# A change to a kernel

A Trainium2 kernel in raw Bass. Each change is traced through the code before it is run; then its result is given, and at the end why.

## The inputs

From the reference program:

~~~python
D_MODEL = 1024
BATCH = 1
SEQ = 256
DEPTH = 1
HEAD_DIM = 64
FOX_HEADS = 8
DIFF_HEADS = 4
FOX_WIDTH = FOX_HEADS * HEAD_DIM
DIFF_WIDTH = DIFF_HEADS * 2 * HEAD_DIM
MIX_WIDTH = FOX_WIDTH + DIFF_WIDTH
IN_WIDTH = 3 * FOX_WIDTH + FOX_HEADS + 3 * DIFF_WIDTH
D_FF = ((8 * D_MODEL // 3 + 255) // 256) * 256
BLOCK_Q = 128
EPS = 1e-6
PLE_DIM = 256
SGU_CHUNK = 128
SGU_GROUPS = 8
SGU_WIDTH = D_MODEL
SGU_GROUP_DIM = SGU_WIDTH // SGU_GROUPS
ATT_HEADS = 16
ATT_WIDTH = ATT_HEADS * HEAD_DIM
MOBA_BLOCK = 256
MOBA_TOPK = 3
Q_CHUNK = 64
REL_BUCKETS = 32
REL_MAX_DIST = 1024
D_FF_2 = 4 * D_MODEL
SPLITS = (SGU_WIDTH, SGU_WIDTH, ATT_WIDTH, ATT_WIDTH, ATT_WIDTH, D_MODEL, D_MODEL)
IN_COLS = sum(SPLITS)
_gather_blocks = jax.vmap(jax.vmap(lambda blocks, idx: blocks[idx]))
_drawn_inputs = setup_inputs
def setup_inputs(seed=0):
    out = dict(first_inputs(seed))
    for name, value in second_inputs(seed + 1).items():
        if name != "x":
            out[name + "_2"] = value
    return out
def setup_inputs(seed=0):
    import zlib
    import numpy as np
    out = dict(_drawn_inputs(seed))
    spreads = {}
    factors = {'ln1_g': 8.0,
     'ln2_g': 8.0,
     'b_f': 8.0,
     'fox_qk_g': 8.0,
     'diff_qk_g': 8.0,
     'diff_lam': 3.128,
     'diff_norm_g': 25.732,
     'ln_v_g_2': 41.912,
     'ln_v_b_2': 64.0,
     'norm_ple_g_2': 200.0,
     'norm_mix_g_2': 8.0,
     'b_sgu_spatial_2': 8.0,
     'rel_bias_2': 27.093,
     'norm_ffn_g_2': 8.0,
     'p_2': 8.0,
     'w_ple_gate_2': 8.0,
     'w_ple_proj_2': 8.0}
    for name, (base, spread) in spreads.items():
        noise = np.random.default_rng([zlib.crc32(name.encode()), seed]).standard_normal(out[name].shape)
        drawn = base * np.exp(spread * noise) if base else spread * noise
        out[name] = __import__('jax').numpy.asarray(drawn.astype(out[name].dtype))
    for name, factor in factors.items():
        out[name] = (out[name] * factor).astype(out[name].dtype)
    return out
~~~

## The kernel

This version passes the check below. Parts that the changes do not touch are left out, as marked.

~~~python
from contextlib import ExitStack
from math import exp as _exp
import numpy as np
import concourse.bass as bass
from concourse import mybir
F32 = mybir.dt.float32
F32R = mybir.dt.float32r
ALU = mybir.AluOpType
ACT = mybir.ActivationFunctionType
AX = mybir.AxisListType.X
P = 128
D = 1024
S = 256
TB = S // P
KC = D // P
HD = 64
FOX, DIFF, MOBA = 8, 4, 16
GATE = HD + FOX
W = 512
DFF = 2816
DFF2 = 4096
EPS = 1e-6
MASKED = -1e30
BUCKETS = 32
LAM_INIT = 0.8 - 0.6 * _exp(0.0)
SKEW = 384
RAW, SPL = 5, 3
STAGE = 19820
C_ID, C_MASK, C_ALIBI, C_HOT = 0, 128, 384, 1408
C_ALL = C_HOT + SKEW
V_LN1, V_B1, V_LN2, V_MIX, V_FFN, V_PLE, V_BS, V_QK, V_DN = 0, 8, 24, 32, 40, 48, 56, 64, 68
V_ALL = 69
V_EARLY = V_LN2
V_C = V_ALL + 3
PAIRS = FOX // 2 + DIFF + MOBA // 2
FOX_P, DIFF_P = FOX // 2, DIFF
BETWEEN = {"fox": (2, 1, 2, 1, 2), 1: (2, 1, 2, 1, 1), 2: (3, 1, 1, 0, 1), 3: (2, 0, 2, 0, 1),
           "diff": (2, 0, 1, 0, 1), 7: (1, 0, 1, 0, 2),
           "moba": (2, 0, 1, 0, 1), 8: (2, 0, 1, 0, 0), 15: (2, 1, 1, 1, 1)}
def kind_of(u):
    return "fox" if u < FOX_P else "diff" if u < FOX_P + DIFF_P else "moba"
def plan():
    tiles, slabs, order = [], [], []
    def tile(name, n, chunks, operand, width=W):
        tiles.append(dict(name=name, n=n, K=chunks, operand=operand, width=width))
        return len(tiles) - 1
    def slab(T, weight, col, k0, chunks=4, width=W):
        s = len(slabs)
        slabs.append(dict(weight=weight, row=k0 * P, chunks=chunks, col=col, cols=width))
        return [("piece", dict(T=T, k=k0 + j, slab=s, off=j * width, first=j == 0, last=j == chunks - 1))
                for j in range(chunks)]
    def whole(name, n, weight, col, operand, width=W):
        T = tile(name, n, KC, operand, width)
        return slab(T, weight, col, 0, 4, width) + slab(T, weight, col, 4, 4, width) + [("evac", T)]
    def long(name, n, weight, operand, chunks):
        T = tile(name, n, chunks, operand)
        out = []
        for k0 in range(0, chunks, 4):
            out += slab(T, weight, n * W, k0, min(4, chunks - k0))
        return out + [("evac", T)]
    def halves(name, weight, col, operand, ahead, between, after=()):
        Ts = [tile(name, n, KC, operand) for n in range(2)]
        out = slab(Ts[0], weight, col, 0) + ahead + slab(Ts[1], weight, col + W, 0) + between
        for n, T in enumerate(Ts):
            out += slab(T, weight, col + n * W, 4) + [("evac", T)] + (after[n] if after else [])
        return out
    def insert(items, *at):
        out = list(items)
        for pos, steps in sorted(at, reverse=True, key=lambda x: x[0]):
            out[pos:pos] = steps
        return out
    def attention(us, filler, late=()):
        filler = list(filler)
        def fill(n):
            out = []
            while n > 0 and filler:
                it = filler.pop(0)
                out.append(it)
                n -= it[0] in ("piece", "ada")
            while filler and filler[0][0] not in ("piece", "ada"):
                out.append(filler.pop(0))
            return out
        out = []
        for u in us:
            moba, c = kind_of(u) == "moba", BETWEEN.get(u, BETWEEN[kind_of(u)])
            if u != us[-1]:
                out += [("scores", u + 1)]
            if moba and u != us[0]:
                out += [("back", u - 1)]
            out += fill(c[0]) + [("probsT", (u, 0))] + fill(c[1])
            if u + 2 <= us[-1]:
                out += [("heads", u + 2)]
            out += fill(c[2])
            if kind_of(u) != "diff":
                out += [("probsT", (u, 1))] + fill(c[3])
            out += [("values", u)] + fill(c[4])
        late = filler + list(late)
        if moba:
            out += late[:3] + [("back", us[-1])]
            late = late[3:]
        return out + late
    def turns(kind, n, pairs):
        return [("turn", (kind, n, h)) for h in pairs]
    def parts(kind, n, pairs):
        return [("part", (kind, n, h)) for h in pairs]
    ada = [("ada", j) for j in range(3 * KC)]
    fox = [tile("fox", n, KC, "h") for n in range(2)]
    def column(j):
        return [("col", j), ("part0", j)]
    def rows(j):
        return [("chunk", j), ("rows", j)]
    early = [("split", None)]
    order += [("cond", 0), ("chunk", 0), ("sums0", 0), ("norm", 0), ("rows", 0), ("early", 0), *early, ("xT", 0), *column(0)]
    order += [*rows(1), ("xT", 1), *early, *column(1)]
    for j in range(KC):
        slabs.append(dict(weight="w_in", row=j * P, chunks=1, col=0, cols=2 * W))
        pair = [("piece", dict(T=fox[n], k=j, slab=j, off=n * W, first=n == 0, last=n == 1)) for n in range(2)]
        if j < KC - 2:
            order += [pair[0], *rows(j + 2), pair[1], ("xT", j + 2), *column(j + 2), *early]
            order += {KC - 4: [("setup", 0)], KC - 3: early + [("relbias", 0)]}.get(j, [])
        elif j == KC - 2:
            order += [pair[0], *early, ("vectors", 0)]
            second = pair[1]
        else:
            order += [pair[0], ("evac", fox[0]), second, pair[1], ("evac", fox[1])]
    order += early + [("fgate", 0), ("unit", 0), ("logf", 0), ("unit", 1)]
    now = whole("fox", 2, "w_in", 2 * W, "h")
    order += insert(now, (4, early), (5, [("cum", 0)]), (6, [("heads", 0)]))
    tail = []
    for n in range(3):
        tail += whole("diff", n, "w_in", 3 * W + FOX + n * W, "h")
    tail = insert(tail, (11, [("unit", 2)]), (20, [("unit", 3)]), (23, ada[8:10]))
    wo = [tile("w_out", n, KC, "mix") for n in range(2)]
    fill = slab(wo[0], "w_out", 0, 0) + slab(wo[1], "w_out", W, 0)
    tail += insert(fill, *[(j, [ada[10 + j]]) for j in range(8)])
    order += [("scores", 0), ("heads", 1), ("lam", 0)] + tail[:3]
    tail = tail[3:]
    order += attention(list(range(FOX_P + DIFF_P)), tail, ada[18:20] + [("grow", 0)])
    order += [("diffnorm", 0)] + ada[20:21] + turns("diff", 0, (0, 1)) + ada[21:22]
    order += slab(wo[0], "w_out", 0, 4) + [("evac", wo[0])]
# ... lines 141 to 146 left out
        now = whole("gate", n, "w_gate", n * W, "h", width) + whole("up", n, "w_up", n * W, "h", width)
# ... lines 148 to 180 left out
        now = whole("ff1", n, "w_ff1_2", n * W, "h")
# ... lines 182 to 207 left out
TILES, SLABS, ORDER, TURNS = plan()
assert [p["slab"] for kind, p in ORDER if kind == "piece" and p["first"]] == list(range(len(SLABS)))
LAST_SLAB = {p["T"]: p["slab"] for kind, p in ORDER if kind == "piece"}
STREAM = [it for it in ORDER if it[0] in ("split", "ada", "chunk")]
STREAM_AT = {it: n for n, it in enumerate(STREAM)}
def transfers(it):
    return 2 if it[0] == "chunk" else 1
def spread(ap, n):
    return bass.AP(tensor=ap.tensor, offset=ap.offset, ap=[list(d) for d in ap.ap] + [[0, n]])
def backwards(ap):
    d = [list(x) for x in ap.ap]
    step, n = d[-1]
    return bass.AP(tensor=ap.tensor, offset=ap.offset + step * (n - 1), ap=d[:-1] + [[-step, n]])
def twice(ap):
    d = [list(d) for d in ap.ap]
    return bass.AP(tensor=ap.tensor, offset=ap.offset, ap=[d[0], [0, TB], d[1]])
def slabs_before(step, operand):
    n = 0
    for it in ORDER:
        if it == step:
            return n
        if it[0] == "piece" and it[1]["last"] and TILES[it[1]["T"]]["operand"] == operand:
            n = it[1]["slab"] + 1
    raise ValueError(step)
def turned_head(u, i):
    k = kind_of(u)
    if k == "fox":
        return 2 * u + i
    if k == "diff":
        return FOX + u - FOX_P
    return FOX + DIFF + 2 * (u - FOX_P - DIFF_P) + i
def pair_of_turned(j):
    if j < FOX:
        return j // 2
    if j < FOX + DIFF:
        return FOX_P + j - FOX
    return FOX_P + DIFF_P + (j - FOX - DIFF) // 2
def build(nc, A, out):
    ctx = ExitStack()
    with ctx:
        def sem(name):
            return ctx.enter_context(nc.semaphore(name))
        def sb(name, shape, dt=F32, where=None):
            return (where or ctx).enter_context(nc.sbuf_tensor(name, shape, dt))
        PS = ctx.enter_context(nc.psum_tensor("PS", [P, 8, W], F32))
        skew = nc.dram_tensor("skew_dram", [MOBA, SKEW], F32, kind="Internal")
# ... lines 254 to 261 left out
        aff1 = sb("aff1", [P, 2, S], F32, gg)
        gg.close()
        alibi = sb("alibi", [P, DIFF, 2 * P], F32, g)
        AB = sb("AB", [P, 4, KC], F32, g)
# ... lines 266 to 280 left out
        vec = sb("vec", [V_ALL, P], F32, gg)
        crow = sb("crow", [KC, P], F32, gg)
        lamb = sb("lamb", [P, 4, HD], F32, gg)
        lprod = sb("lprod", [P, 2, HD], F32, gg)
        cond = sb("cond", [P, 2, KC], F32, gg)
        hot = sb("hot", [BUCKETS + 1, SKEW], F32, gg)
        table = sb("table", [BUCKETS + 1, MOBA], F32, gg)
        relrow = sb("relrow", [MOBA, SKEW], F32, gg)
        gg.close()
        gg = ExitStack()
        _ = sb("setup_space", [P, 1472], F32, gg)
        xn1 = sb("xn1", [P, TB, D], F32, gg)
        gg.close()
        gg = ExitStack()
        _ = sb("relrow_space", [P, 1024], F32, gg)
# ... lines 296 to 335 left out
        _ = sb("stage_space", [P, STAGE])
# ... lines 337 to 342 left out
        con = sb("con", [P, C_ALIBI])
        identr = sb("identr", [P, P], F32R)
        col = sb("col", [P, V_C + KC])
        cond32 = sb("cond32", [P, KC, 32])
        sel = sb("sel", [P, 1])
        lam = sb("lam", [P, 6])
# ... lines 349 to 356 left out
        ident = con[:, C_ID:C_ID + P]
# ... lines 358 to 366 left out
        cond_in = sem("cond_in")
# ... lines 368 to 370 left out
        first_done = sem("first_done")
# ... lines 372 to 375 left out
        rows_ps = sem("rows_ps")
        row_in = sem("row_in")
# ... lines 378 to 380 left out
        aff_made = sem("aff_made")
# ... lines 382 to 388 left out
        vec_ps = sem("vec_ps")
        col_made = sem("col_made")
# ... lines 391 to 393 left out
        rel_ps = sem("rel_ps")
        rel_row = sem("rel_row")
# ... lines 396 to 410 left out
        xn_dve = sem("xn_dve")
# ... lines 412 to 488 left out
        pool_step = sem("pool_step")
        def slab_view(t, slot, s):
            m = SLABS[s]
            return t[:, slot, 0:m["chunks"] * m["cols"]]
        def home(s):
            return (s // 2 % SPL, s % 2) if s < KC else ((s - KC // 2) % SPL, 0)
        def split_view(t, s):
            slot, half = home(s)
            return t[:, slot, half * 2 * W:half * 2 * W + SLABS[s]["chunks"] * SLABS[s]["cols"]]
        def slabs_under(s):
            slot, half = home(s)
            under = [e for e in range(s) if home(e)[0] == slot and (e >= KC or s >= KC or home(e)[1] == half)]
            return under[-1] + 1 if under else 0
        def landed(eng, it):
            n = STREAM_AT[it]
            eng.wait_ge(raw_in[n % RAW], 16 * sum(transfers(STREAM[m]) for m in range(n % RAW, n + 1, RAW)))
            return n % RAW
        def bank0(T):
            return 2 * (T % 2)
        def tile_ps(T):
            return PS[:, bank0(T):bank0(T) + TB, 0:TILES[T]["width"]]
        def complete(eng, T):
            if T == 0:
                eng.wait_ge(first_done, 1)
            else:
                eng.wait_ge(gemm_done, LAST_SLAB[T] + 1)
        def by_rows(T):
            return TILES[T]["name"] in ("w_out", "ple") and TILES[T]["n"] == 1
        def rows_complete(eng, T, t):
            if by_rows(T) and t == 0:
                eng.wait_ge(rows_done, 1 if TILES[T]["name"] == "w_out" else 2)
            else:
                complete(eng, T)
        def tile_readers(T):
            name, n = TILES[T]["name"], TILES[T]["n"]
            if name in ("fox", "diff"):
                j = n + (0 if name == "fox" else 3)
                return [(tok_in, j + 1)] + ([(sq_in, n + 1 + (0 if name == "fox" else 2))] if n < 2 else [])
            if name in ("q", "k", "vatt"):
                return [(tok2_in, 2 * ("q", "k", "vatt").index(name) + n + 1)]
            if name in ("w_out2", "ff2"):
                return [(x_done, 2 * ((4 if name == "w_out2" else 6) + n + 1))]
            if name in ("w_out", "down"):
                return [(scaled, 2 * ((0 if name == "w_out" else 2) + n + 1))]
            s, before = {"gate": (r_in, 0), "up": (hid_in, 0), "v": (v_in, 0), "u": (u_in, 0), "ga": (ga_th, 0),
                         "gb": (gb_in, 0), "ff1": (relu_in, 0), "ple_proj": (pp_in, 0), "ple": (ple_th, 0)}[name]
            return [(s, before + n + 1)]
        def turn_bank(q):
            return 4 + (q % 4 if q >= 2 else q % 2)
        def chunk_bank(j):
            return 6 + j % 2
        def row_of(j):
            return mod[:, 0, j % 2 * 256:(j % 2 + 1) * 256]
        def turn_of(key):
# ... lines 543 to 555 left out
        def is_affine(key):
            return key[0] == "norm" and key[1] == 1
        def affine(key):
            h = 2 * (key[2] % 2)
            return affb[:, h:h + 2, :]
        def gain_of(key, c):
            kind, n, h = key
            if kind == "norm" and n >= 2:
                v = (V_MIX, V_FFN, V_PLE)[n - 2] + 2 * h + c
                return col[:, v:v + 1]
            if kind == "diff":
                return col[:, V_ALL + 2:V_ALL + 3]
            return 0.5 if kind == "merge" else None
        def heads_of(u):
            k = kind_of(u)
            if k == "moba":
                c = (u - FOX_P - DIFF_P) * P
                return tok2[:, 0, :, c:c + P], tok2[:, 1, :, c:c + P], 0.125, 1.0, (tok2_in, 4)
            j = 0 if k == "fox" else 3
            c = (u if k == "fox" else u - FOX_P) * P
            gq, gk = (V_ALL, V_QK + 1) if k == "fox" else (V_ALL + 1, V_QK + 3)
            return (tok1[:, j, :, c:c + P], tok1[:, j + 1, :, c:c + P],
                    col[:, gq:gq + 1], col[:, gk:gk + 1], (qk_ready, 2 if k == "fox" else 4))
        def scores_sb(u):
            return (sc2 if kind_of(u) == "moba" else sc1)[:, u % 2]
        def probs_T(u):
            return pt2 if kind_of(u) == "moba" else pt1
        def heads_bank(u):
            return 7 if kind_of(u) == "moba" else 4
        def probs_bank(u, n):
            return (4, 6)[n] if kind_of(u) == "moba" else 6
        def grow_bank(i):
            return (5, 6)[i]
        def squares_of(n, t, h):
            if n in (3, 4):
                return mod[:, t, :]
            return (None, xnb, xnb, None, None, fin)[n][:, t, h * W:(h + 1) * W]
        NSETUP = 6
        NROWS = 10
        QB = ((0, P), (P, 3 * P))
        block = ctx.enter_context(nc.Block())
        @block.sync
        def _(sp):
            sp.dma_start(crow[:, :], A["c"].rearrange("a (r q) -> (a r) q", q=P)).then_inc(cond_in, 16)
            sp.dma_start(con[:, C_ID:C_ID + P], A["constants"][:, C_ID:C_ID + P]).then_inc(cond_in, 16)
            for n, it in enumerate(STREAM):
                if it == ("chunk", 0):
                    sp.dma_start(x[:, :, :], A["x"][0].rearrange("(t p) d -> p t d", p=P)).then_inc(x_in, 16)
                elif it == ("split", 4):
                    for name, v in (("ln2_g", V_LN2), ("norm_mix_g_2", V_MIX), ("norm_ffn_g_2", V_FFN),
                                    ("norm_ple_g_2", V_PLE)):
                        sp.dma_start(vec[v:v + KC, :], A[name].rearrange("a (r q) -> (a r) q", q=P)).then_inc(vec_in, 16)
                    sp.dma_start(vec[V_BS:V_BS + KC, :], A["b_sgu_spatial_2"][0]).then_inc(vec_in, 16)
                elif it == ("split", 3):
                    for name, r in (("fox_qk_g", V_QK), ("diff_qk_g", V_QK + 2)):
                        for h in range(2):
                            sp.dma_start(vec[r:r + 2, h * HD:(h + 1) * HD], A[name][0]).then_inc(vec_in, 16)
                    sp.dma_start(vec[V_DN:V_DN + 1, :], A["diff_norm_g"]).then_inc(vec_in, 16)
                elif it == ("split", 2):
                    for r in (0, HD):
                        sp.dma_start(wfg[:, :, r:r + FOX], A["w_in"][0, :, 3 * W:3 * W + FOX].rearrange("(c p) h -> p c h", p=P)
                                     ).then_inc(gate_w_in, 16)
                if n >= RAW:
                    kind, i = STREAM[n - RAW]
                    if kind == "ada":
                        sp.wait_ge(ada_used, i - KC + 1)
                    elif kind == "chunk":
                        sp.wait_ge(rows_ps, i + 1)
                    else:
                        sp.wait_ge(lo_made, i + 1)
                if it[0] == "chunk":
                    dst = raw[:, n % RAW, :].rearrange("p (k a c) -> p k a c", k=KC, a=2)
                    for a in range(2):
                        c = a * D + it[1] * P
                        sp.dma_start(dst[:, :, a, :], A["w_ada"][0, :, c:c + P].rearrange("(k p) c -> p k c", p=P)
                                     ).then_inc(raw_in[n % RAW], 16)
                    continue
                if it[0] == "ada":
                    pack, k = divmod(it[1], KC)
                    w, dst = A["w_ada"], raw[:, n % RAW, :]
                    src = w[0, k * P:(k + 1) * P, pack * 4 * W:(pack + 1) * 4 * W]
                else:
                    m = SLABS[it[1]]
                    src = A[m["weight"]][0, m["row"]:m["row"] + m["chunks"] * P,
                                         m["col"]:m["col"] + m["cols"]].rearrange("(c p) n -> p c n", p=P)
                    dst = slab_view(raw, n % RAW, it[1]).rearrange("p (c n) -> p c n", c=m["chunks"])
                sp.dma_start(dst, src).then_inc(raw_in[n % RAW], 16)
            for n in range(2 * TB):
                t, h = divmod(n, 2)
                sp.wait_ge(out_made, n + 1)
                sp.dma_start(out[0, t * P:(t + 1) * P, h * W:(h + 1) * W], fin[:, t, h * W:(h + 1) * W]
                             ).then_inc(out_done, 16)
            sp.wait_ge(out_done, 16 * 2 * TB)
        @block.tensor
        def _(pe):
            reader = {}
            def take(*banks):
                for b in banks:
                    for s, v in reader.pop(b, ()):
                        pe.wait_ge(s, v)
            def products(out_ap, pairs):
                for n, (a, b) in enumerate(pairs):
                    last = pe.matmul(out_ap, a, b, start=(n == 0), stop=(n == len(pairs) - 1))
                return last
            def operand_ready(T, k):
                name = TILES[T]["operand"]
                if name == "mix":
                    if k < 4:
                        pe.wait_ge(mix_lo, k + 1)
                    else:
                        pe.wait_ge(turn_lo, TURNS[("diff", 0, (k - 4) // 2)] + 1)
                elif TILES[T]["name"] in ("fox", "diff"):
                    pe.wait_ge(part_lo, k + 1)
                elif name == "p":
                    pe.wait_ge(p_lo, 1)
                elif name == "hid":
                    kind = "hid" if TILES[T]["K"] == DFF // P else "hid2"
                    pe.wait_ge(turn_lo, TURNS[(kind, k // 4, k % 4 // 2)] + 1)
                else:
                    tn = TILES[T]["name"]
                    key = {"gate": ("norm", 1), "up": ("norm", 1),
                           "w_out2": ("merge",), "ff1": ("norm", 3), "ple": ("norm", 4)}.get(tn, ("norm", 2))
                    key = ("merge", k // 4, k % 4 // 2) if key == ("merge",) else (*key, k // 2)
                    pe.wait_ge(turn_lo, TURNS[key] + 1)
            def operand(T, k, t):
                name = TILES[T]["operand"]
                big = hidT1 if TILES[T]["K"] == DFF // P else hidT2
                src = {"h": hT, "mix": mixT, "p": pT, "hid": big}[name]
                return src[:, 0, k, t * P:(t + 1) * P], src[:, 1, k, t * P:(t + 1) * P]
            for it in ORDER:
                kind, i = it
                if kind == "piece":
                    T, k, s, off = i["T"], i["k"], i["slab"], i["off"]
                    width = TILES[T]["width"]
                    if i["first"]:
                        pe.wait_ge(hi_made, s + 1)
                        pe.wait_ge(lo_made, s + 1)
                    if k == 0 and T >= 2:
                        for ready in tile_readers(T - 2):
                            pe.wait_ge(*ready)
                    operand_ready(T, k)
                    def product(k, off, t):
                        wh = split_view(whi, s)[:, off:off + width]
                        wl = split_view(wlo, s)[:, off:off + width]
                        ah, al = operand(T, k, t)
                        o = PS[:, bank0(T) + t, 0:width]
                        end = k == TILES[T]["K"] - 1
                        pe.matmul(o, ah, wh, start=(k == 0), stop=False)
                        pe.matmul(o, ah, wl, start=False, stop=False)
                        return pe.matmul(o, al, wh, start=False, stop=end)
# ... lines 706 to 718 left out
                        last = product(k, off, t)
                    if i["last"]:
                        last.then_inc(gemm_done, 1)
                    elif (T, k) == (0, KC - 1):
                        last.then_inc(first_done, 1)
                elif kind == "cond":
                    pe.wait_ge(cond_in, 32)
                    pe.transpose(PS[:, 5, 0:KC], crow[:, :], ident[0:KC, 0:KC]).then_inc(c_ps, 1)
                    reader[5] = [(c_col, 1)]
                elif kind == "early":
                    pe.wait_ge(early_in, 32)
                    take(5)
                    pe.transpose(PS[:, 5, 0:V_EARLY], vec[0:V_EARLY, :], ident[0:V_EARLY, 0:V_EARLY]).then_inc(early_ps, 1)
                    reader[5] = [(early_col, 1)]
                elif kind == "rows":
                    if i == 0:
                        pe.wait_ge(cond_made, 1)
                    slot = landed(pe, ("chunk", i))
                    b = 4 + i % 2
                    take(b)
                    for k in range(KC):
                        r = 32 * (k % 4)
                        last = pe.matmul(PS[r:r + 32, b, 0:256], cond32[:, k, :], raw[:, slot, k * 256:(k + 1) * 256],
                                         start=k < 4, stop=k >= 4)
                    last.then_inc(rows_ps, 1)
                    reader[b] = [(row_in, i + 1)]
                elif kind == "xT":
                    b = chunk_bank(i)
                    take(b)
                    pe.wait_ge(xn_act, 1)
                    pe.wait_ge(xn_dve, 1)
                    for t in range(TB):
                        pe.transpose(PS[:, b, t * P:(t + 1) * P], xn1[:, t, i * P:(i + 1) * P], ident)
                    reader[b] = [(aff_made, i + 1)]
                elif kind == "col":
                    pe.wait_ge(row_in, i + 1)
                    if i == 0:
                        pe.wait_ge(sel_made, 1)
                    for a in range(2):
                        last = pe.matmul(PS[:, chunk_bank(i), S + a:S + a + 1], row_of(i)[:, a * P:(a + 1) * P], sel[:, :],
                                         start=True, stop=True)
                    last.then_inc(col_ps, 1)
                elif kind == "vectors":
                    pe.wait_ge(vec_in, 16 * NROWS)
                    take(5)
                    pe.transpose(PS[:, 5, 0:V_ALL], vec[:, :], ident[0:V_ALL, 0:V_ALL]).then_inc(vec_ps, 1)
                    reader[5] = [(col_made, 1)]
                elif kind == "relbias":
                    pe.wait_ge(table_set, 1)
                    pe.wait_ge(setup_in, 16 * NSETUP)
                    take(4)
                    pe.matmul(PS[0:MOBA, 4, 0:SKEW], table[:, :], hot[:, :], start=True, stop=True).then_inc(rel_ps, 1)
                    reader[4] = [(rel_row, 1)]
                elif kind == "ada":
                    pack, k = divmod(i, KC)
                    slot = landed(pe, it)
# ... lines 775 to 948 left out
        @block.scalar
        def _(act):
            own = 0
            act.dma_start(vec[V_LN1:V_LN1 + KC, :], A["ln1_g"].rearrange("a (r q) -> (a r) q", q=P)).then_inc(early_in, 16)
            act.dma_start(vec[V_B1:V_B1 + 2 * KC, :], A["b_ada"][:, 0:2 * D].rearrange("a (r q) -> (a r) q", q=P)
                          ).then_inc(early_in, 16)
            def squares(n, h):
                if n == 1:
                    act.wait_ge(rel_out, 16)
                if n in (3, 4):
                    act.wait_ge(sums_made, 4 * (n - 1) + 2 * h)
                for t in range(TB):
                    act.wait_ge(x_done, 2 * (2 * n - 2 + h) + t + 1)
                    act.activation(squares_of(n, t, h), x[:, t, h * W:(h + 1) * W], ACT.Square,
                                   accum_out=nss[:, n, t, h:h + 1]).then_inc(sums_made, 1)
            for it in ORDER:
                kind, i = it
                if kind == "split":
                    slot = landed(act, it)
                    if slabs_under(i):
                        act.wait_ge(gemm_done, slabs_under(i))
                    act.activation(split_view(whi, i), slab_view(raw, slot, i), ACT.Copy).then_inc(hi_made, 1)
                elif kind == "sums0":
                    act.wait_ge(x_in, 16)
                    act.activation(xn1[:, 0, :], x[:, 0, :], ACT.Square, accum_out=nss[:, 0, 0, 0:1]).then_inc(sums0_made, 1)
                elif kind == "rows":
                    act.wait_ge(rows_ps, i + 1)
                    if i >= 2:
                        act.wait_ge(col_ps, i - 1)
                    act.activation(row_of(i), PS[:, 4 + i % 2, 0:256], ACT.Copy).then_inc(row_in, 1)
                elif kind == "part0":
                    act.wait_ge(aff_made, i + 1)
                    act.activation(hT[:, 0, i, :], aff1[:, i % 2, :], ACT.Copy).then_inc(part_hi, 1)
                elif kind == "cond":
                    act.wait_ge(c_col, 1)
                    act.activation(cond[:, 0, :], col[:, V_C:V_C + KC], ACT.Tanh, scale=0.5).then_inc(cond_th, 1)
                elif kind == "setup":
                    act.wait_ge(zeroed, 1)
                    act.wait_ge(gate_w_in, 32)
                    act.activation(wfgs[:, 0], wfg[:, :, :], ACT.Copy).then_inc(wfg_hi, 1)
                elif kind == "lam":
                    act.wait_ge(lam_dot, 1)
                    act.activation(lam[:, 2:4], lam[:, 0:2], ACT.Exp).then_inc(lam_exp, 1)
                elif kind == "grow":
                    act.wait_ge(g_ps, i + 1)
# ... lines 994 to 998 left out
                elif kind == "norm" and i < 2:
                    act.wait_ge(norm_rs, i + 1)
                    act.activation((xn1, xnb)[i][:, 0, :], x[:, 0, :], ACT.Copy, scale=nrs[:, i, 0:1]).then_inc(xn_act, 1)
                elif kind == "part" or kind == "turn" and not is_affine(i):
                    q = TURNS[i]
# ... lines 1004 to 1008 left out
                    if kind == "part":
                        act.wait_ge(turn_aff, q_affine(i) + 1)
                        act.activation(hi, affine(i), ACT.Copy).then_inc(turn_hi, 1)
                    else:
                        act.wait_ge(turned, q + 1)
                        gain = gain_of(i, 0)
                        if gain is None or isinstance(gain, float):
                            act.activation(hi.rearrange("p c s -> p (c s)"), PS[:, b, :], ACT.Copy,
                                           scale=1.0 if gain is None else gain).then_inc(turn_hi, 1)
                        else:
                            for c in range(2):
# ... lines 1020 to 1086 left out
                elif kind == "evac":
                    T = i
# ... lines 1089 to 1091 left out
                    def rows(out, func, factor, n):
                        act.wait_ge(norm_rs, n + 1)
                        for t in range(TB):
                            last = act.activation(out[:, t, :], PS[:, bank0(T) + t, :], func, scale=factor[:, n, t:t + 1])
                        return last
# ... lines 1097 to 1142 left out
        def _(dve):
            own = [0]
            def then(ins):
                ins.then_inc(dve_step, 1)
                own[0] += 1
                dve.wait_ge(dve_step, own[0])
            def whole(t):
                return t.bitcast(F32)
            dve.memset(table[BUCKETS:BUCKETS + 1, :], MASKED).then_inc(table_set, 1)
            for it in ORDER:
                kind, i = it
                if kind == "split":
# ... lines 1155 to 1158 left out
                    dve.tensor_tensor(split_view(wlo, i), slab_view(raw, slot, i),
                                      whole(split_view(whi, i)), ALU.subtract).then_inc(lo_made, 1)
                elif kind == "cond":
                    dve.wait_ge(c_ps, 1)
                    dve.tensor_copy(col[:, V_C:V_C + KC], PS[:, 5, 0:KC]).then_inc(c_col, 1)
                    dve.tensor_reduce(sel[:, :], ident[:, 0:P:32], AX, ALU.add).then_inc(sel_made, 1)
                    dve.wait_ge(c_col, 1)
                    dve.wait_ge(cond_th, 1)
# ... lines 1167 to 1170 left out
                elif kind == "early":
                    dve.wait_ge(early_ps, 1)
                    dve.tensor_copy(col[:, 0:V_EARLY], PS[:, 5, 0:V_EARLY]).then_inc(early_col, 1)
                    dve.wait_ge(early_col, 1)
                    dve.tensor_scalar(col[:, V_B1 + KC:V_LN2], col[:, V_B1 + KC:V_LN2], 1.0, None, ALU.add
# ... lines 1176 to 1180 left out
                elif kind == "col":
                    b = chunk_bank(i)
                    dve.wait_ge(col_ps, i + 1)
                    dve.wait_ge(ab0_made, 1 + i)
                    dve.tensor_scalar(AB[:, 1, i:i + 1], PS[:, b, S:S + 1], col[:, V_B1 + i:V_B1 + i + 1], None, ALU.add)
                    dve.scalar_tensor_tensor(out=AB[:, 0, i:i + 1], in0=PS[:, b, S + 1:S + 2],
                                             scalar=col[:, V_B1 + KC + i:V_B1 + KC + i + 1],
                                             in1=col[:, V_LN1 + i:V_LN1 + i + 1], op0=ALU.add, op1=ALU.mult
                                             ).then_inc(ab0_made, 1)
                    dve.wait_ge(ab0_made, 2 + i)
                    dve.tensor_scalar(aff1[:, i % 2, :], PS[:, b, 0:S], AB[:, 0, i:i + 1], AB[:, 1, i:i + 1],
                                      ALU.mult, ALU.add).then_inc(aff_made, 1)
                elif kind == "part0":
                    dve.wait_ge(part_hi, i + 1)
                    dve.wait_ge(aff_made, i + 1)
                    dve.tensor_tensor(hT[:, 1, i, :], aff1[:, i % 2, :], whole(hT[:, 0, i, :]), ALU.subtract
                                      ).then_inc(part_lo, 1)
                elif kind == "vectors":
                    dve.wait_ge(vec_ps, 1)
                    then(dve.tensor_copy(col[:, V_LN2:V_ALL], PS[:, 5, V_LN2:V_ALL]))
                    dve.tensor_scalar(col[:, V_ALL:V_ALL + 1], col[:, V_QK:V_QK + 1], HD ** -0.5, None, ALU.mult)
                    dve.tensor_scalar(col[:, V_ALL + 1:V_ALL + 2], col[:, V_QK + 2:V_QK + 3], HD ** -0.5, None, ALU.mult)
                    dve.tensor_scalar(col[:, V_ALL + 2:V_ALL + 3], col[:, V_DN:V_DN + 1], 1.0 - LAM_INIT, None,
                                      ALU.mult).then_inc(col_made, 1)
                elif kind == "setup":
                    dve.wait_ge(cond_in, 32)
                    dve.tensor_copy(identr[:, :], ident)
                    dve.memset(ones[:, :], 1.0)
                    dve.wait_ge(gate_w_in, 32)
                    dve.wait_ge(wfg_hi, 1)
                    dve.tensor_tensor(wfgs[:, 1], wfg[:, :, :], whole(wfgs[:, 0]), ALU.subtract).then_inc(wfg_lo, 1)
                elif kind == "lam":
                    dve.wait_ge(setup_in, 16 * NSETUP)
# ... lines 1214 to 1219 left out
                                             op0=ALU.add, op1=ALU.subtract).then_inc(lam_made, 1)
                elif kind == "relbias":
                    dve.wait_ge(rel_ps, 1)
                    dve.tensor_copy(relrow[:, :], PS[0:MOBA, 4, 0:SKEW]).then_inc(rel_row, 1)
                elif kind == "ada" and i % KC == KC - 1:
                    pack = i // KC
                    dve.wait_ge(ada_used, i - KC + 1)
# ... lines 1227 to 1230 left out
                    def columns(b, j0):
                        return PS[:, b, :].rearrange("p (c j r) -> p j c r", c=4, j=4)[:, j0:j0 + 2, :, 0]
# ... lines 1233 to 1438 left out
                elif kind == "evac":
                    T = i
# ... lines 1441 to 1502 left out
            def then(ins):
                ins.then_inc(pool_step, 1)
                own[0] += 1
                pool.wait_ge(pool_step, own[0])
            def inverse_root(dst, sums, width):
                then(pool.tensor_scalar(dst, sums, 1.0 / width, EPS, ALU.mult, ALU.add))
                n = dst.shape[-1]
                return pool.tensor_tensor(dst, dst, expo[:, 0:n], ALU.pow)
# ... lines 1511 to 1593 left out
def q_affine(key):
    return key[2]
# ... lines 1596 to 1611 left out
_INS = ["x", "c", "ln1_g", "ln2_g", "w_ada", "b_ada", "w_in", "b_f", "fox_qk_g", "diff_qk_g", "diff_lam",
# ... lines 1613 to 1615 left out
def kernel(**inputs):
# ... lines 1617 to 1620 left out
    for name in _INS + ["constants"]:
        a = constants() if name == "constants" else np.ascontiguousarray(inputs[name])
        arrays[f"in_{name}"] = a
        args[name] = nc.dram_tensor(f"in_{name}", a.shape, mybir.dt.from_np(a.dtype), kind="ExternalInput").ap()
    result = nc.dram_tensor("out_x", (1, S, D), F32, kind="ExternalOutput").ap()
# ... lines 1626 to 1629 left out
~~~

## The check

Each version is built for the chip and then run in the instruction-level simulator with its race detector on. The run must end, and the outputs must be finite and agree with the reference within bounds. A version can fail by a data race, a semaphore race, a deadlock, NaN or inf, wrong values, a read of memory that it has not written, or a refusal by the build. The simulator fills memory that was never written with NaN and refuses most reads of bytes that still belong to an earlier tile.

## Change 1, to the kernel above

~~~diff
--- before.py
+++ after.py
@@ -104,37 +104,38 @@
     def parts(kind, n, pairs):
         return [("part", (kind, n, h)) for h in pairs]
     ada = [("ada", j) for j in range(3 * KC)]
-    fox = [tile("fox", n, KC, "h") for n in range(2)]
-    def column(j):
-        return [("col", j), ("part0", j)]
+    fox = [tile("fox", n, KC, "h") for n in range(3)]
     def rows(j):
         return [("chunk", j), ("rows", j)]
     early = [("split", None)]
-    order += [("cond", 0), ("chunk", 0), ("sums0", 0), ("norm", 0), ("rows", 0), ("early", 0), *early, ("xT", 0), *column(0)]
-    order += [*rows(1), ("xT", 1), *early, *column(1)]
+    order += [("cond", 0), ("chunk", 0), ("sums0", 0), ("norm", 0), ("rows", 0), ("early", 0), ("xT", 0), ("col", 0), *early,
+              ("part0", 0)]
     for j in range(KC):
-        slabs.append(dict(weight="w_in", row=j * P, chunks=1, col=0, cols=2 * W))
-        pair = [("piece", dict(T=fox[n], k=j, slab=j, off=n * W, first=n == 0, last=n == 1)) for n in range(2)]
-        if j < KC - 2:
-            order += [pair[0], *rows(j + 2), pair[1], ("xT", j + 2), *column(j + 2), *early]
-            order += {KC - 4: [("setup", 0)], KC - 3: early + [("relbias", 0)]}.get(j, [])
-        elif j == KC - 2:
-            order += [pair[0], *early, ("vectors", 0)]
-            second = pair[1]
+        slabs.append(dict(weight="w_in", row=j * P, chunks=1, col=0, cols=3 * W))
+        step = [("piece", dict(T=fox[n], k=j, slab=j, off=n * W, first=n == 0, last=n == 2)) for n in range(3)]
+        if j < KC - 1:
+            order += rows(j + 1) + step[:1] + [("xT", j + 1), ("col", j + 1), *early, ("part0", j + 1)]
+            if j < KC - 2:
+                order += step[1:]
+                order += [("setup", 0)] if j == KC - 3 else []
+            else:
+                order += [("relbias", 0)]
+                held = step[1:]
         else:
-            order += [pair[0], ("evac", fox[0]), second, pair[1], ("evac", fox[1])]
+            for n in range(3):
+                order += (held[n - 1:n] if n else early + [("vectors", 0)]) + step[n:n + 1] + [("evac", fox[n])]
     order += early + [("fgate", 0), ("unit", 0), ("logf", 0), ("unit", 1)]
-    now = whole("fox", 2, "w_in", 2 * W, "h")
-    order += insert(now, (4, early), (5, [("cum", 0)]), (6, [("heads", 0)]))
     tail = []
     for n in range(3):
         tail += whole("diff", n, "w_in", 3 * W + FOX + n * W, "h")
-    tail = insert(tail, (11, [("unit", 2)]), (20, [("unit", 3)]), (23, ada[8:10]))
+    tail = insert(tail, (5, [("cum", 0)]), (6, [("heads", 0)]), (9, [("scores", 0), ("heads", 1), ("lam", 0)]),
+                  (11, [("unit", 2)]), (20, [("unit", 3)]), (23, ada[8:10]))
     wo = [tile("w_out", n, KC, "mix") for n in range(2)]
     fill = slab(wo[0], "w_out", 0, 0) + slab(wo[1], "w_out", W, 0)
     tail += insert(fill, *[(j, [ada[10 + j]]) for j in range(8)])
-    order += [("scores", 0), ("heads", 1), ("lam", 0)] + tail[:3]
-    tail = tail[3:]
+    ahead = 16
+    order += tail[:ahead]
+    tail = tail[ahead:]
     order += attention(list(range(FOX_P + DIFF_P)), tail, ada[18:20] + [("grow", 0)])
     order += [("diffnorm", 0)] + ada[20:21] + turns("diff", 0, (0, 1)) + ada[21:22]
     order += slab(wo[0], "w_out", 0, 4) + [("evac", wo[0])]
@@ -491,25 +492,24 @@
             m = SLABS[s]
             return t[:, slot, 0:m["chunks"] * m["cols"]]
         def home(s):
-            return (s // 2 % SPL, s % 2) if s < KC else ((s - KC // 2) % SPL, 0)
+            return s % SPL
         def split_view(t, s):
-            slot, half = home(s)
-            return t[:, slot, half * 2 * W:half * 2 * W + SLABS[s]["chunks"] * SLABS[s]["cols"]]
+            return t[:, home(s), 0:SLABS[s]["chunks"] * SLABS[s]["cols"]]
         def slabs_under(s):
-            slot, half = home(s)
-            under = [e for e in range(s) if home(e)[0] == slot and (e >= KC or s >= KC or home(e)[1] == half)]
-            return under[-1] + 1 if under else 0
+            return max(0, s - SPL + 1)
         def landed(eng, it):
             n = STREAM_AT[it]
             eng.wait_ge(raw_in[n % RAW], 16 * sum(transfers(STREAM[m]) for m in range(n % RAW, n + 1, RAW)))
             return n % RAW
         def bank0(T):
-            return 2 * (T % 2)
+            return 2 * T if T < 3 else 2 * ((T - 3) % 2)
+        def tile_under(T):
+            return T - 3 if T < 5 else T - 2
         def tile_ps(T):
             return PS[:, bank0(T):bank0(T) + TB, 0:TILES[T]["width"]]
         def complete(eng, T):
-            if T == 0:
-                eng.wait_ge(first_done, 1)
+            if T < 2:
+                eng.wait_ge(first_done, T + 1)
             else:
                 eng.wait_ge(gemm_done, LAST_SLAB[T] + 1)
         def by_rows(T):
@@ -596,8 +596,6 @@
         block = ctx.enter_context(nc.Block())
         @block.sync
         def _(sp):
-            sp.dma_start(crow[:, :], A["c"].rearrange("a (r q) -> (a r) q", q=P)).then_inc(cond_in, 16)
-            sp.dma_start(con[:, C_ID:C_ID + P], A["constants"][:, C_ID:C_ID + P]).then_inc(cond_in, 16)
             for n, it in enumerate(STREAM):
                 if it == ("chunk", 0):
                     sp.dma_start(x[:, :, :], A["x"][0].rearrange("(t p) d -> p t d", p=P)).then_inc(x_in, 16)
@@ -690,9 +688,11 @@
                     if i["first"]:
                         pe.wait_ge(hi_made, s + 1)
                         pe.wait_ge(lo_made, s + 1)
-                    if k == 0 and T >= 2:
-                        for ready in tile_readers(T - 2):
+                    if k == 0 and tile_under(T) >= 0:
+                        for ready in tile_readers(tile_under(T)):
                             pe.wait_ge(*ready)
+                    if (T, k) == (2, 0):
+                        take(4, 5)
                     operand_ready(T, k)
                     def product(k, off, t):
                         wh = split_view(whi, s)[:, off:off + width]
@@ -719,8 +719,10 @@
                         last = product(k, off, t)
                     if i["last"]:
                         last.then_inc(gemm_done, 1)
-                    elif (T, k) == (0, KC - 1):
+                    elif T < 2 and k == KC - 1:
                         last.then_inc(first_done, 1)
+                    if (T, k) == (2, KC - 1):
+                        reader[4] = reader[5] = tile_readers(T)
                 elif kind == "cond":
                     pe.wait_ge(cond_in, 32)
                     pe.transpose(PS[:, 5, 0:KC], crow[:, :], ident[0:KC, 0:KC]).then_inc(c_ps, 1)
@@ -734,41 +736,39 @@
                     if i == 0:
                         pe.wait_ge(cond_made, 1)
                     slot = landed(pe, ("chunk", i))
-                    b = 4 + i % 2
+                    b = chunk_bank(i)
                     take(b)
                     for k in range(KC):
                         r = 32 * (k % 4)
                         last = pe.matmul(PS[r:r + 32, b, 0:256], cond32[:, k, :], raw[:, slot, k * 256:(k + 1) * 256],
                                          start=k < 4, stop=k >= 4)
                     last.then_inc(rows_ps, 1)
-                    reader[b] = [(row_in, i + 1)]
                 elif kind == "xT":
                     b = chunk_bank(i)
-                    take(b)
                     pe.wait_ge(xn_act, 1)
                     pe.wait_ge(xn_dve, 1)
                     for t in range(TB):
-                        pe.transpose(PS[:, b, t * P:(t + 1) * P], xn1[:, t, i * P:(i + 1) * P], ident)
-                    reader[b] = [(aff_made, i + 1)]
+                        pe.transpose(PS[:, b, S + t * P:S + (t + 1) * P], xn1[:, t, i * P:(i + 1) * P], ident)
                 elif kind == "col":
                     pe.wait_ge(row_in, i + 1)
                     if i == 0:
                         pe.wait_ge(sel_made, 1)
                     for a in range(2):
-                        last = pe.matmul(PS[:, chunk_bank(i), S + a:S + a + 1], row_of(i)[:, a * P:(a + 1) * P], sel[:, :],
+                        last = pe.matmul(PS[:, chunk_bank(i), a:a + 1], row_of(i)[:, a * P:(a + 1) * P], sel[:, :],
                                          start=True, stop=True)
                     last.then_inc(col_ps, 1)
+                    reader[chunk_bank(i)] = [(aff_made, i + 1)]
                 elif kind == "vectors":
                     pe.wait_ge(vec_in, 16 * NROWS)
-                    take(5)
-                    pe.transpose(PS[:, 5, 0:V_ALL], vec[:, :], ident[0:V_ALL, 0:V_ALL]).then_inc(vec_ps, 1)
-                    reader[5] = [(col_made, 1)]
+                    take(7)
+                    pe.transpose(PS[:, 7, 0:V_ALL], vec[:, :], ident[0:V_ALL, 0:V_ALL]).then_inc(vec_ps, 1)
+                    reader[7] = [(col_made, 1)]
                 elif kind == "relbias":
                     pe.wait_ge(table_set, 1)
                     pe.wait_ge(setup_in, 16 * NSETUP)
-                    take(4)
-                    pe.matmul(PS[0:MOBA, 4, 0:SKEW], table[:, :], hot[:, :], start=True, stop=True).then_inc(rel_ps, 1)
-                    reader[4] = [(rel_row, 1)]
+                    take(6)
+                    pe.matmul(PS[0:MOBA, 6, 0:SKEW], table[:, :], hot[:, :], start=True, stop=True).then_inc(rel_ps, 1)
+                    reader[6] = [(rel_row, 1)]
                 elif kind == "ada":
                     pack, k = divmod(i, KC)
                     slot = landed(pe, it)
@@ -949,6 +949,8 @@
         @block.scalar
         def _(act):
             own = 0
+            act.dma_start(crow[:, :], A["c"].rearrange("a (r q) -> (a r) q", q=P)).then_inc(cond_in, 16)
+            act.dma_start(con[:, C_ID:C_ID + P], A["constants"][:, C_ID:C_ID + P]).then_inc(cond_in, 16)
             act.dma_start(vec[V_LN1:V_LN1 + KC, :], A["ln1_g"].rearrange("a (r q) -> (a r) q", q=P)).then_inc(early_in, 16)
             act.dma_start(vec[V_B1:V_B1 + 2 * KC, :], A["b_ada"][:, 0:2 * D].rearrange("a (r q) -> (a r) q", q=P)
                           ).then_inc(early_in, 16)
@@ -975,7 +977,7 @@
                     act.wait_ge(rows_ps, i + 1)
                     if i >= 2:
                         act.wait_ge(col_ps, i - 1)
-                    act.activation(row_of(i), PS[:, 4 + i % 2, 0:256], ACT.Copy).then_inc(row_in, 1)
+                    act.activation(row_of(i), PS[:, chunk_bank(i), 0:256], ACT.Copy).then_inc(row_in, 1)
                 elif kind == "part0":
                     act.wait_ge(aff_made, i + 1)
                     act.activation(hT[:, 0, i, :], aff1[:, i % 2, :], ACT.Copy).then_inc(part_hi, 1)
@@ -1182,13 +1184,13 @@
                     b = chunk_bank(i)
                     dve.wait_ge(col_ps, i + 1)
                     dve.wait_ge(ab0_made, 1 + i)
-                    dve.tensor_scalar(AB[:, 1, i:i + 1], PS[:, b, S:S + 1], col[:, V_B1 + i:V_B1 + i + 1], None, ALU.add)
-                    dve.scalar_tensor_tensor(out=AB[:, 0, i:i + 1], in0=PS[:, b, S + 1:S + 2],
+                    dve.tensor_scalar(AB[:, 1, i:i + 1], PS[:, b, 0:1], col[:, V_B1 + i:V_B1 + i + 1], None, ALU.add)
+                    dve.scalar_tensor_tensor(out=AB[:, 0, i:i + 1], in0=PS[:, b, 1:2],
                                              scalar=col[:, V_B1 + KC + i:V_B1 + KC + i + 1],
                                              in1=col[:, V_LN1 + i:V_LN1 + i + 1], op0=ALU.add, op1=ALU.mult
                                              ).then_inc(ab0_made, 1)
                     dve.wait_ge(ab0_made, 2 + i)
-                    dve.tensor_scalar(aff1[:, i % 2, :], PS[:, b, 0:S], AB[:, 0, i:i + 1], AB[:, 1, i:i + 1],
+                    dve.tensor_scalar(aff1[:, i % 2, :], PS[:, b, S:2 * S], AB[:, 0, i:i + 1], AB[:, 1, i:i + 1],
                                       ALU.mult, ALU.add).then_inc(aff_made, 1)
                 elif kind == "part0":
                     dve.wait_ge(part_hi, i + 1)
@@ -1197,7 +1199,7 @@
                                       ).then_inc(part_lo, 1)
                 elif kind == "vectors":
                     dve.wait_ge(vec_ps, 1)
-                    then(dve.tensor_copy(col[:, V_LN2:V_ALL], PS[:, 5, V_LN2:V_ALL]))
+                    then(dve.tensor_copy(col[:, V_LN2:V_ALL], PS[:, 7, V_LN2:V_ALL]))
                     dve.tensor_scalar(col[:, V_ALL:V_ALL + 1], col[:, V_QK:V_QK + 1], HD ** -0.5, None, ALU.mult)
                     dve.tensor_scalar(col[:, V_ALL + 1:V_ALL + 2], col[:, V_QK + 2:V_QK + 3], HD ** -0.5, None, ALU.mult)
                     dve.tensor_scalar(col[:, V_ALL + 2:V_ALL + 3], col[:, V_DN:V_DN + 1], 1.0 - LAM_INIT, None,
@@ -1220,7 +1222,7 @@
                                              op0=ALU.add, op1=ALU.subtract).then_inc(lam_made, 1)
                 elif kind == "relbias":
                     dve.wait_ge(rel_ps, 1)
-                    dve.tensor_copy(relrow[:, :], PS[0:MOBA, 4, 0:SKEW]).then_inc(rel_row, 1)
+                    dve.tensor_copy(relrow[:, :], PS[0:MOBA, 6, 0:SKEW]).then_inc(rel_row, 1)
                 elif kind == "ada" and i % KC == KC - 1:
                     pack = i // KC
                     dve.wait_ge(ada_used, i - KC + 1)
~~~

### Trace

**Step 1. The hunks in order.**
- `plan`: `fox` becomes three tiles. Early slabs grow to `cols=3 * W`. `column` goes. Rows, pieces, `setup`, `relbias` and `vectors` move. The separate fox 2 `whole` goes. `cum`, `heads 0`, `scores 0`, `heads 1` and `lam` enter `tail`. `ahead = 16` replaces 3.
- `home`, `split_view`, `slabs_under`: one slab per slot, `s % SPL`.
- `bank0`, `tile_under`, `complete`: T=0,1,2 take banks 0-1, 2-3, 4-5, and later tiles alternate banks 0 and 2. `first_done` counts to 2.
- Sync and scalar: the `crow` and `con` loads change queue.
- Tensor pieces: `take(4, 5)` before T=2, and `reader[4] = reader[5] = tile_readers(T)` after it.
- `rows` moves from banks 4/5 to `chunk_bank` 6/7. `xT` goes to columns 256-511 and loses its `take`. `col` writes columns 0 and 1. `vectors` goes to bank 7 and `relbias` to bank 6.
- Scalar and vector reads follow these places.

**Step 2. Slabs and splits.** An early slab is 1536 columns. Whole slabs of 4 x 512 = 2048 use the same slots, so it fits. Offsets 0, 512 and 1024 cover the three tiles. Split s waits `gemm_done >= s - 2`, that is, slab s-3 finished. First trips: splits 0, 1 and 2 wait for nothing. Middle: split 5 waits 3, and slab 2's fox 2 piece is issued at j=2, before it. Split 8, placed at j=7, waits 6; slab 5 ends at j=5. Split 9 waits 7; slab 6 ends with the held fox 2 k=6 piece, issued before. `first` runs 0 to 7 in sequence, and slab 6 survives in slot 0 until split 9. This closes. How later splits are placed lies in left-out lines.

**Step 3. Tile completion and banks.** `elif T < 2 and k == KC - 1` gives `first_done` 1 for fox 0 and 2 for fox 1. `LAST_SLAB[2]` is 7, so T=2 waits `gemm_done >= 8`, which slab 7's last piece supplies. T=3 waits for T=0's readers, T=4 for T=1's, T=5 for T=3's; banks 0, 2, 0 agree. Before T=2, bank 5 was read under `early_col`, and `take(4, 5)` waits for that. Afterwards `tile_readers(2)` is `(tok_in, 3)`, popped by the next taker of bank 4. Closed for the printed users.

**Step 4. Early loop, cyclic waits?** At i=0: PE `rows` waits `cond_made`; ACT copies on `rows_ps`; PE `col` waits `row_in`; DVE `col` waits `col_ps`; split 0 and `part0` follow; piece k=0 waits `part_lo >= 1`. At i=2, `take(6)` waits `aff_made >= 1`, and ACT's overwrite of `row_of` waits `col_ps >= 1`. At i=7 the same with `aff_made >= 6`. `relbias` takes bank 6 after `aff_made >= 7`, and `vectors` takes bank 7 after `aff_made >= 8`. No cycle here.

**Step 5. Is a bank shared by PE and ACT without order?** ACT reads `PS[:, chunk_bank(i), 0:256]` after `rows_ps`. PE's `xT` writes columns 256-511 of the same bank, waiting only on `xn_act` and `xn_dve`. For i=0 the `norm` activation that raises `xn_act` precedes the ACT row copy, so it does not order that copy. `row_in` is awaited only at `col`, after `xT`. The Trainium skill's PSUM page says a TensorE write and a ScalarE read of one bank and quadrant at once collide even at disjoint columns. This is a real hazard. The bytes are disjoint, and whether the two overlap in time depends on timing: for i >= 1 a six-matmul piece (at least) stands between, for i=0 only the `early` transpose.

**Step 6. Moved queue loads.** `crow` and `con` still raise `cond_in` to 32, and ACT can issue DMAs. Both PE and DVE wait for 32. Closes.

**Step 7. The tail, by count.** Each `whole` is eight pieces and an evac. Expanded, `tail` begins: pieces 0-4, `cum`, piece 5, `heads 0`, pieces 6-7, evac, `scores 0`, `heads 1`, `lam`, pieces 9 and 10 of the list. That is 16 entries holding 10 pieces. What remains before `w_out` is 6 pieces of diff 1, 8 of diff 2, and ada 8 and 9: 16 countable items (previously 21 + 2 = 23). Then come, alternating:
- 17 ada 10, 18 wo0 k=0
- 19 ada 11, 20 wo0 k=1
- 21 ada 12, 22 wo0 k=2
- 23 ada 13, 24 wo0 k=3

**Step 8. Do the `w_out` pieces now come before their operand?** `operand_ready` says for `mix`, k < 4: `pe.wait_ge(mix_lo, k + 1)`. Chunk k is 128 wide, the two 64-wide heads of fox pair k, so chunk 3 needs `("values", 3)`. `BETWEEN` is unchanged:
- u=0, (2,1,2,1,2): items 1-8.
- u=1, (2,1,2,1,1): items 9-15.
- u=2, (3,1,1,0,1): items 16-18 first, including wo0 k=0, needing pair 0, whose values are issued. Then 19, then 20 (k=1, pair 1 issued), `values 2`, then 21.
- u=3, (2,0,2,0,1): items 22 and 23. Item 22 is k=2, pair 2, whose values are issued.
- Then `probsT (3,0)`, `heads 5`, and `fill(c[2])` with c[2]=2: items 24 and 25. Item 24 is wo0 k=3, waiting `mix_lo >= 4`.
- Only after that come `probsT (3,1)` and `values 3`.

PE therefore waits at item 24 for the result of pair 3, whose value products stand later in PE's own stream.

**Step 9. Could something release it?** In the old plan 23 countable items preceded ada 10, so u=3's c[2] reached only ada 10 and wo0 k=0, and k=3 fell in u=5, after `values 3`. That resolves why the same fill table worked. The line that raises `mix_lo` is left out, but a fourth mix chunk cannot be formed before its value products. Waits in PE's stream hold everything behind them. A left-out pass over `order` could move pieces, but no printed line does.

**Step 10. Units and heads.** Units 2 and 3 come earlier in the filler than before, ahead of `heads 4`. No added fault.

**Step 11. Weighing.** Two faults stand. The shared bank in step 5 is met earlier in time but rests on overlap at disjoint bytes. The `mix_lo` wait in step 8 stops every schedule: PE halts in u=3 before `values 3`, and all engines behind it stall. The expected failure is a hang, with a bank conflict as the second possibility.

Verdict before the run: it deadlocks (chance of passing: 7 in 100).

### Result

The version failed with a data race.

~~~text
PsumBankConflict: PSUM bank conflict (core 0): PE WRITE(PS) and the earlier Activation READ(PS) both use PSUM bank 6, partitions 0-31, and nothing orders them: the earlier instruction is Activation instruction #8 and engine PE is only synchronized with Activation instructions through #7.
Prior Instruction I-5345 : ACT Activation wait:S[rows_ps]>=1 out=[dt.float32@mod_set:[[1536, 128], [1, 256]]] in=[dt.float32@PS_set+3072:[[4096, 128], [1, 256]], 0, 1, 0] func=ActivationFunctionType.Copy  update:S[row_in]++1
Current Instruction I-392 :  PE Matmult wait:S[xn_dve]>=1 out=[dt.float32@PS_set+3328:[[4096, 128], [1, 128]]] in=[dt.float32@con_set:[[384, 128], [1, 128]], dt.float32@xn1_set:[[2048, 128], [1, 128]]] start_tensor_calc=True stop_tensor_calc=True is_transpose=True tile_size=(128, 128) tile_position=(0, 0) 
~~~

## Trying a fix

Step 5 found it: the current PE transpose writes bank 6 from column 256; Activation #8, raising `row_in`, reads columns 0-255, and PE knows Activation only through #7. `xT` must wait for `row_in`. Step 8's `mix_lo` stall, hidden behind it, needs seven fewer fillers before unit 3.

~~~diff
--- before.py
+++ after.py
@@ -35,5 +35,5 @@
 PAIRS = FOX // 2 + DIFF + MOBA // 2
 FOX_P, DIFF_P = FOX // 2, DIFF
-BETWEEN = {"fox": (2, 1, 2, 1, 2), 1: (2, 1, 2, 1, 1), 2: (3, 1, 1, 0, 1), 3: (2, 0, 2, 0, 1),
+BETWEEN = {"fox": (2, 1, 2, 1, 2), 1: (1, 0, 1, 0, 1), 2: (1, 1, 1, 0, 0), 3: (2, 0, 2, 0, 1),
            "diff": (2, 0, 1, 0, 1), 7: (1, 0, 1, 0, 2),
            "moba": (2, 0, 1, 0, 1), 8: (2, 0, 1, 0, 0), 15: (2, 1, 1, 1, 1)}
@@ -746,4 +746,5 @@
                 elif kind == "xT":
                     b = chunk_bank(i)
+                    pe.wait_ge(row_in, i + 1)
                     pe.wait_ge(xn_act, 1)
                     pe.wait_ge(xn_dve, 1)
~~~

The row copy needs only `rows_ps`, already raised, so the new wait closes no cycle. Units 0 to 2 now take 8, 3 and 3 fillers; items 15 and 16 open unit 3, ada 10 is item 17, and `w_out` k=3 is item 24, in unit 5 after `values 3`. Unit step 3 still precedes `heads 4`. The remaining risk is bank use and split placement in left-out lines after the three-tile start; a pass is somewhat more likely than not. Chance of passing: 60 in 100.

The patched version passed the check.

The pass confirms the order on banks 6 and 7 and that the two hunks together end the run; the patched version was not run on a chip. The wait cures the printed conflict and gives up the overlap of the row copy with the transposes. For i >= 2 the row copy also waits for `col_ps >= i - 1`, not only for `rows_ps`; that increment comes from `("col", i - 2)`, earlier in PE's stream, so there is still no cycle. The `BETWEEN` hunk moves seven fillers behind the first three units. By the printed counts two fewer before unit 3 would already put item 24 after `values 3`, so seven were not needed for that. It was not tested alone, and the stall it addresses rests on a left-out line that raises `mix_lo`.

## Why change 1 failed

The Trainium skill's PSUM page gives the rule: accesses of two engines to one bank and quadrant must be ordered, even at disjoint columns. Before the change, rows stood in banks 4/5 and transposes in 6/7, and `reader[b] = [(row_in, i + 1)]` guarded the reuse.

A chip is exposed too: by that page, overlapping accesses raise `PSUM_COLLISION`, and the reader mostly gets wrong data. Whether they would overlap here was not run.

The trace in hindsight. Step 5 found the exact pair, but step 11 misranked it, saying it "rests on overlap at disjoint bytes". That assumed the verdict needs the accesses to coincide in time. The race detector reports a missing order, and step 5's own lines showed one at `("xT", 0)`, long before `attention`. Its remark that a piece stands between for i >= 1 is no protection either: that piece's waits do not include `row_in` for the new chunk.

Steps 7 and 8 recount correctly: 16 countable items, with `w_out` chunk 3 as item 24, ahead of `values 3`. That hang is likely but no run showed it, and the increment of `mix_lo` is not printed. The patched version does not have that order: item 24 now comes after `values 3`.

To carry over. When a change makes two engines use one PSUM bank and quadrant, check that their accesses are ordered: here the write must wait for the read's own semaphore, or for one whose increment is itself ordered after the completion of that read. Disjoint columns or intervening instructions do not stand in for it, and such a missing order counts as a certain failure in this check.
